# A change to a kernel

A Trainium2 kernel in raw Bass. Each change is traced through the code before it is run; then its result is given, and at the end why.

## The inputs

From the reference program:

~~~python
D_MODEL = 1024
BATCH = 1
SEQ = 1024
DEPTH = 1
DEC_BATCH = 8
DEC_SEQ = 4
PAST_LEN = 4096
PAGE_SIZE = 128
D_MIX = D_MODEL
HG_WIDTH = D_MIX // 2
HG_HEADS = 4
HG_DK = HG_WIDTH // HG_HEADS
HG_DV = HG_DK
HG_CHUNK = 64
NSA_WIDTH = D_MIX - HG_WIDTH
NSA_HEADS = 8
NSA_DK = NSA_WIDTH // NSA_HEADS
NSA_KV_HEADS = 2
NSA_GROUP = NSA_HEADS // NSA_KV_HEADS
CMP_STRIDE = 16
CMP_BLOCK = 32
CMP_PARTS = CMP_BLOCK // CMP_STRIDE
CMP_HIDDEN = 4 * NSA_DK
SLC_BLOCK = 64
SLC_TOPK = 16
WINDOW = 512
WIN_QBLOCK = 128
SLC_QBLOCK = 16
N_KV_SLOTS = 4
D_FF = 2816
CONV_W = 3
EPS = 1e-6
COL_KV = N_KV_SLOTS * NSA_KV_HEADS * NSA_DK
COL_WIN = 2 * NSA_KV_HEADS * NSA_DK
COL_GATE = 3 * NSA_HEADS
SPLITS = (HG_WIDTH, HG_WIDTH, HG_WIDTH, HG_WIDTH, NSA_WIDTH, COL_KV, COL_WIN, COL_GATE)
D_IN = 4 * HG_WIDTH + NSA_WIDTH + COL_KV + COL_WIN + COL_GATE
kernel_name = "hgrn2_nsa_convffn_hybrid_step"
_drawn_inputs = setup_inputs
def setup_inputs(seed: int = 0) -> dict:
    key = jax.random.key(seed)
    ks = jax.random.split(key, 24)
    f32 = jnp.float32
    nrm = lambda k, shape, scale=1.0: scale * jax.random.normal(k, shape, f32)
    n_pages = PAST_LEN // PAGE_SIZE
    n_used = DEC_BATCH * n_pages
    n_pool = n_used + n_used // 4
    win_len = min(WINDOW, PAST_LEN)
    page_table = jax.random.permutation(ks[3], n_pool)[:n_used].reshape(DEC_BATCH, n_pages).astype(jnp.int32)
    return {
        "x_prompt": nrm(ks[0], (BATCH, SEQ, D_MODEL)),
        "x_sample": nrm(ks[1], (DEC_BATCH, DEC_SEQ, D_MODEL)),
        "cache_nsa_kv": nrm(ks[2], (DEPTH, n_pool, PAGE_SIZE, N_KV_SLOTS, NSA_KV_HEADS, NSA_DK)),
        "cache_win_kv": nrm(ks[4], (DEPTH, DEC_BATCH, win_len, 2, NSA_KV_HEADS, NSA_DK)),
        "state_hgrn": nrm(ks[5], (DEPTH, DEC_BATCH, HG_HEADS, HG_DK, HG_DV), 0.3),
        "state_ffn_conv": nrm(ks[6], (DEPTH, DEC_BATCH, CONV_W - 1, D_FF)),
        "page_table": page_table,
        "norm1": 1.0 + nrm(ks[7], (DEPTH, D_MODEL), 0.05),
        "w_in": nrm(ks[8], (DEPTH, D_MODEL, D_IN), D_MODEL ** -0.5),
        "hg_lb_logits": nrm(ks[9], (DEPTH + 1, HG_WIDTH)),
        "hg_norm": 1.0 + nrm(ks[10], (DEPTH, HG_WIDTH), 0.05),
        "cmp_pe": nrm(ks[11], (DEPTH, 2, CMP_PARTS, CMP_STRIDE, NSA_DK), 0.5),
        "cmp_w1": nrm(ks[12], (DEPTH, 2, CMP_PARTS, CMP_STRIDE, NSA_DK, CMP_HIDDEN), (CMP_BLOCK * NSA_DK) ** -0.5),
        "cmp_w2": nrm(ks[13], (DEPTH, 2, CMP_HIDDEN, NSA_DK), CMP_HIDDEN ** -0.5),
        "w_out": nrm(ks[14], (DEPTH, D_MIX, D_MODEL), D_MIX ** -0.5),
        "norm2": 1.0 + nrm(ks[15], (DEPTH, D_MODEL), 0.05),
        "w_gate": nrm(ks[16], (DEPTH, D_MODEL, D_FF), D_MODEL ** -0.5),
        "w_val": nrm(ks[17], (DEPTH, D_MODEL, D_FF), D_MODEL ** -0.5),
        "conv_w": nrm(ks[18], (DEPTH, CONV_W, D_FF), CONV_W ** -0.5),
        "conv_b": nrm(ks[19], (DEPTH, D_FF), 0.02),
        "w_down": nrm(ks[20], (DEPTH, D_FF, D_MODEL), D_FF ** -0.5),
        "norm_f": 1.0 + nrm(ks[21], (D_MODEL,), 0.05),
    }
def setup_inputs(seed=0):
    import zlib
    import numpy as np
    out = dict(_drawn_inputs(seed))
    spreads = {}
    factors = {'conv_b': 5.743}
    for name, (base, spread) in spreads.items():
        noise = np.random.default_rng([zlib.crc32(name.encode()), seed]).standard_normal(out[name].shape)
        drawn = base * np.exp(spread * noise) if base else spread * noise
        out[name] = jnp.asarray(drawn.astype(out[name].dtype))
    for name, factor in factors.items():
        out[name] = (out[name] * factor).astype(out[name].dtype)
    return out
~~~

## The kernel

This version passes the check below. Parts that the changes do not touch are left out, as marked.

~~~python
from contextlib import ExitStack
import concourse.bass as bass
from concourse import mybir
F32 = mybir.dt.float32
F32R = mybir.dt.float32r
I32 = mybir.dt.int32
U32 = mybir.dt.uint32
ALU = mybir.AluOpType
ACT = mybir.ActivationFunctionType
AX = mybir.AxisListType
P = 128
D = 1024
KD = D // P
T = 1024
DB, DS = 8, 4
DT = DB * DS
TOK = T + DT
NT = T // P + 1
# ... lines 19 to 26 left out
FF = 2816
QW = D // 4
PW = 352
# ... lines 30 to 39 left out
class Steps:
    def __init__(self, eng, sem, base=0):
        self.eng, self.sem, self.base, self.n = eng, sem, base, 0
    def __call__(self, ins):
        self.n += 1
        ins.then_inc(self.sem, 1)
        self.eng.wait_ge(self.sem, self.base + self.n)
# ... lines 47 to 52 left out
    at = np.arange(P + DT)
# ... lines 54 to 74 left out
def project_in(nc, io, keep, scratch, consts_sb):
# ... lines 76 to 97 left out
    with ExitStack() as ctx:
        sb = lambda name, shape, dt=F32: ctx.enter_context(nc.sbuf_tensor(name, shape, dt))
        sem = lambda name: counted(ctx.enter_context(nc.semaphore(name)), consts_sb["used"][1])
# ... lines 101 to 128 left out
        xt_ready, low_added, w1H_ready = sem("p1_xt_ready"), sem("p1_low_added"), sem("p1_w1H_ready")
# ... lines 130 to 139 left out
        kept = [sem("p1_kept_dve"), sem("p1_kept_act")]
# ... lines 141 to 146 left out
        def rows(t):
            return P if t < NT - 1 else DT
        def evacuate(eng, u, kind, g, a, n0, nw, copy, gate=None, lows=None):
# ... lines 150 to 392 left out
        def _(pe):
# ... lines 394 to 404 left out
            def unit(u):
# ... lines 406 to 411 left out
                if u >= 8:
                    pe.wait_ge(kept[on_act[u - 8]], nth[u - 8])
# ... lines 414 to 438 left out
def prompt_attention(nc, io, keep, scratch, consts_sb):
# ... lines 440 to 442 left out
    NQ = T // P
# ... lines 444 to 490 left out
    with ExitStack() as ctx:
        sb = lambda name, shape, dt=F32: ctx.enter_context(nc.sbuf_tensor("a4_" + name, shape, dt))
        sem = lambda name: ctx.enter_context(nc.semaphore("p4_" + name))
# ... lines 494 to 537 left out
        def _(sp):
# ... lines 539 to 554 left out
            for a in range(NG * NQ):
# ... lines 556 to 563 left out
                if a == NQ + 4:
                    sp.wait_ge(qL_ready, R)
                    for t in range(2):
                        sp.wait_ge(oT_out[t], 16 * (NQ // 2 + 1))
                        rows = slice(t * P, t * P + P)
                        done = consts_sb["soft"][f"p5_front_in{t}"]
                        sp.dma_start(keep["o_front"][:, t, 0:HGW], scratch["o_mix"][rows, 0:HGW]).then_inc(done, 16)
                        sp.dma_start(keep["o_front"][:, t, HGW:D].rearrange("p (k c) -> p k c", k=4),
                                     scratch["o_T"][:, rows].rearrange("(k p) c -> p k c", p=P)).then_inc(done, 16)
                        sp.dma_start(keep["x_front"][:, t], io["x_prompt"][0, rows, :]).then_inc(done, 16)
            for i in range(2):
                sp.wait_ge(oT_out[i], 16 * (NG * NQ // 2))
# ... lines 576 to 661 left out
        def _(dve):
            forget(dve, consts_sb["used"][7])
            for e in range(4):
                dve.wait_ge(kH_ready, e + 1)
                at = (slice(None), e // 2, slice(512 * (e % 2), 512 * (e % 2) + 512))
                nc.vector.scalar_tensor_tensor(KT[1][:, 1][at], pt[e % 3][:].rearrange("p b c -> p (b c)"), SCALE, KT[1][:, 0][at].bitcast(F32),
                                               ALU.mult, ALU.subtract).then_inc(kL_ready, 1)
# ... lines 669 to 680 left out
            def maximum(u, b):
                s = ps[(u.fill0 + b) % 2]
                dve.wait_ge(s_ready, u.fill0 + b + 1)
                if u.kind == CMP:
# ... lines 685 to 688 left out
                    nc.vector.tensor_tensor(Pc[u.g][:, 2 * b:2 * b + 2].rearrange("p r t n -> p (r t) n"), s3,
                                            m.unsqueeze(2).to_broadcast([P, 2 * NQ, CB]), ALU.subtract).then_inc(cs_ready, 1)
# ... lines 691 to 714 left out
            def rest_of(u, k):
# ... lines 716 to 719 left out
                nc.vector.tensor_tensor(lo, src, hi.bitcast(F32), ALU.subtract).then_inc(l_ready, 1)
# ... lines 721 to 748 left out
        def _(pe):
# ... lines 750 to 800 left out
            def values(u, k):
                G = u.group0 + k
                a = u.g * NQ + u.qt
                out = acc[:]
                pe.wait_ge(l_ready, G + 1)
                if u.kind == SLC and k == 0:
                    if a == NQ:
                        pe.wait_ge(vL_ready, 2)
                    if a >= 1:
                        pe.wait_ge(half_ready, a)
                done = u.kind == WND and k == u.groups - 1
                if u.pair and done:
                    nc.tensor.matmul(out, VC[:, 0, u.g, :], PcH[:], start=False, stop=False)
                    last = nc.tensor.matmul(out, VC[:, 0, u.g, :], PcL[:], start=False, stop=True)
                else:
                    v = V2[u.g][:, u.kind - 1, u.blocks[k], :]
                    nc.tensor.matmul(out, v, PTH[:, G % 3, :], start=(u.kind == SLC and k == 0), stop=False)
                    last = nc.tensor.matmul(out, v, PTL[:, G % 3, :], start=False, stop=False)
                last.then_inc(pv_ready, 1)
                if done and not u.pair:
                    nc.tensor.matmul(out, VC[:, 1, u.g, :], PcH[:], start=False, stop=False)
                    nc.tensor.matmul(out, VC[:, 1, u.g, :], PcL[:], start=False, stop=True).then_inc(pv_ready, 1)
# ... lines 823 to 843 left out
def project_out(nc, io, keep, scratch, consts_sb):
    ident, hf = consts_sb["ident"], keep["hf"]
    with ExitStack() as ctx:
        sb = lambda name, shape: ctx.enter_context(nc.sbuf_tensor("a5_" + name, shape, F32))
        sem = lambda name: ctx.enter_context(nc.semaphore("p5_" + name))
# ... lines 849 to 857 left out
        py = [ctx.enter_context(nc.psum_tensor(f"py{i}", [P, 512], F32)) for i in range(4)]
# ... lines 859 to 862 left out
        g2_in, x1_out = sem("g2_in"), [soft["p5_x1_out0"], soft["p5_x1_out1"]]
        o_in = [sem(f"o_in{i}") for i in range(3)]
# ... lines 865 to 871 stand in the diff
        NF = FF // P
        conv = keep["conv_rows"]
# ... lines 874 to 907 left out
        def _(pool):
# ... lines 909 to 916 left out
            for t in range(NT):
                r = rows_of(t)
                pool.wait_ge(x1_ready, 2 * t + 2)
# ... lines 920 to 925 stand in the diff
        def _(act):
# ... lines 927 to 944 left out
            for t in range(NT):
# ... lines 946 to 961 left out
                if t == 5:
                    act.wait_ge(hT_kept, 10)
# ... lines 964 to 974 stand in the diff
            def rest_of_w(k):
                dve.wait_ge(wH_ready, k + 1)
                nc.vector.tensor_tensor(wL5[:, k], w5[k // 4][:, k % 4], wH5[:, k].bitcast(F32), ALU.subtract).then_inc(wL_ready, 1)
            def rest_of_o(t):
                r = rows_of(t)
                for h in range(2):
                    dve.wait_ge(oT_kept, 2 * t + h + 1)
                    low = oL[:, t % 2, 4 * h:4 * h + 4, 0:r] if t < NT - 1 else oH[:, t % 2, 4 * h:4 * h + 4, r:2 * r]
                    nc.vector.tensor_tensor(low, to[h][:, :, 0:r] if h == 0 or t == NT - 1 else o_T(t),
                                            oH[:, t % 2, 4 * h:4 * h + 4, 0:r].bitcast(F32), ALU.subtract).then_inc(oL_ready, 1)
# ... lines 985 to 994 left out
            def keep_hT(t):
                r = rows_of(t)
                for h in range(2):
                    dve.wait_ge(hT_ready, 2 * t + h + 1)
                    for c in range(2):
                        a, b = max(t * P, 528 * c), min(t * P + r, 528 * c + 528)
                        if a < b:
                            last = nc.vector.tensor_tensor(hf[:, c, 4 * h:4 * h + 4, a - 528 * c:b - 528 * c], th[h][:, :, a - t * P:b - t * P],
                                                           g2[:, 4 * h:4 * h + 4].unsqueeze(2).to_broadcast([P, 4, b - a]), ALU.mult)
# ... lines 1004 to 1011 stand in the diff
            for k in range(1, KD):
                rest_of_w(k)
            dve.wait_ge(g2_in, 16)
            for t in range(NT):
# ... lines 1016 to 1029 left out
                norm(t)
                if t >= 1:
# ... lines 1032 to 1046 stand in the diff
                return [(r, oH, wH5, k == 0, False), (r, oH, wL5, False, False), (r, oL, wH5, False, k == KD - 1)]
            if k == 0:
# ... lines 1049 to 1099 left out
M1, M6, M2, M7, M5, M4, M3 = range(7)
def feed_forward(nc, io, keep, scratch, consts_sb):
    ident = consts_sb["ident"]
    NF = FF // P
    HW = TOK // 4
# ... lines 1105 to 1107 left out
    NQ = D // QW
    NGR = NF // 2
    UNITS = NP * NQ
    PIECES = UNITS * NGR
    RING = 4
# ... lines 1113 to 1121 left out
    done_at = {x: n + 1 for n, x in enumerate(order)}
# ... lines 1123 to 1126 left out
    index = {m: n for n, m in enumerate(mats)}
    gate = lambda q: q % 2 == 0
    by_act = [x for x in order if x[1] in (M1, M6, M7) or (x[1] == M4 and gate(x[0]))]
# ... lines 1130 to 1144 stand in the diff
    for q in range(1, LAST, 2):
        pool_order += [(q, r, c) for r in (M2, M5, M3) for c in range(2)]
    pool_order += [(LAST, r, c) for c in range(2) for r in (M2, M5, M3)]
    multiplied_at = {x: n + 1 for n, x in enumerate(pool_order)}
    sums_order = [(q, r) for q in range(NF) for r in (M5, M6, M7, M3)]
    s_at = {x: n + 1 for n, x in enumerate(sums_order)}
    with ExitStack() as ctx:
        sb = lambda name, shape, dt=F32: ctx.enter_context(nc.sbuf_tensor("a6_" + name, shape, dt))
        sem = lambda name: ctx.enter_context(nc.semaphore("p6_" + name))
        U, C, cw = keep["U"], keep["C"], keep["cw"]
        tails = sb("tails", [P, NF, 2 * DB + 2])
        ss, ms, rt = sb("ss", [P, NT, NQ]), sb("ms", [P, NT]), sb("rt", [P, NT])
        with ExitStack() as views:
            view = lambda name, shape, dt=F32: views.enter_context(nc.sbuf_tensor("a6_" + name, shape, dt))
            aH02 = view("aH02", [P, NF, PW], F32R)
            view("behind_aH02", [P, 704])
            with ExitStack() as same:
                aT1 = same.enter_context(nc.sbuf_tensor("a6_aT1", [P, NF, PW], F32))
            aL1 = view("aL1", [P, NF, PW], F32R)
            aH1 = view("aH1", [P, NF, PW], F32R)
            small_tail = view("tail_tok", [2 * DB + 2, FF])
        b0c = sb("b0c", [P, 2, 2, 4, HW], F32R)
# ... lines 1167 to 1173 stand in the diff
        bset.update({(0, M4): b0c[:, 0], (0, M3): b0c[:, 1]})
        bset.update({(1, m): b1[:, m] for m in range(7)})
        BH, BL = (lambda c, m: bset[c, m][:, 0]), (lambda c, m: bset[c, m][:, 1])
        WH, WL = (lambda n: ring[n % SLOTS][:, 0]), (lambda n: ring[n % SLOTS][:, 1])
        aT = [keep["aT02"], aT1, keep["aT02"]]
        aL = [keep["aL02"], aL1, keep["aL02"]]
        aH = [aH02, aH1, aH02]
        wdraw, wdH, wdL = keep["raw"][:].rearrange("p k n -> p (k n)"), keep["wdH"], keep["wdL"]
# ... lines 1182 to 1187 stand in the diff
        w_used, ss_clear = sem("w_used"), sem("ss_clear")
        soft = consts_sb["soft"]
        wu_in = [soft[f"p6_wu_in{a}"] for a in range(2)]
        wd_in = [soft[f"p6_wd_in{i}"] for i in range(RING)]
        front_ready = [sem(f"front_in{j}") for j in range(NGR)]
        a_in = [None, soft["p6_a_in1"], soft["p6_a_in2"]]
# ... lines 1194 to 1204 left out
        def out_bank(q, r, c):
            if r in (M1, M6, M7, M4):
                return bank[(0, 6)[q % 2] + c][:, 0:HW]
            return bank[(2 if r == M2 else 4) + c][:, 0:HW]
        def part_of_w(q, r):
            k, side = {M1: (0, 0), M2: (1, 0), M4: (1, 1), M7: (0, 1), M3: (1, 0)}[r]
# ... lines 1211 to 1213 left out
        def b_source(c, m):
            k, side = {M1: (0, 0), M5: (0, 0), M6: (0, 0), M7: (0, 1), M2: (1, 0), M4: (1, 0), M3: (1, 1)}[m]
            return quarter(c, k, side)
# ... lines 1217 to 1221 left out
        def released(eng, i):
            n, g = i // NGR, i % NGR
            if g < NGR - 1:
                eng.wait_ge(w_used, (NGR - 1) * n + g + 1)
# ... lines 1226 to 1229 left out
        def next_pair(n, g):
            return (n // NQ + 1, NEXT[n % NQ, g]) if n // NQ + 1 < NP and (n % NQ, g) in NEXT else None
        prompt = lambda u, s: u[:, s:s + T]
        sample = lambda u, s: u[:, 2 + T:].rearrange("p (b t) -> p b t", b=DB)[:, :, s:s + DS]
        left = lambda c: slice(2 * HW * c, 2 * HW * c + HW)
        right = lambda c: slice(2 * HW * c + HW, 2 * HW * c + 2 * HW)
        all_split = lambda q: max(index[q, r] for r in range(7)) + 1
        @block.sync
        def _(sp):
# ... lines 1239 to 1245 stand in the diff
                sp.dma_start(raw[q % 2][:], w_up[q % 2][:, :, 2 * P * i:2 * P * i + 2 * P]).then_inc(wu_in[q % 2], 16)
            def pair_out(i, j, c=None):
                q = 2 * i + 1
                e = 1 if c is None else c
                sp.wait_ge(multiplied, multiplied_at[q, M5 if j else M3, e])
                if j:
                    sp.wait_ge(added, added_at[q, M4, e])
                at = slice(0, TOK) if c is None else slice(2 * HW * c, 2 * HW * c + 2 * HW)
                sp.dma_start(scratch["a_T"][2 * i + j][:, at], C[j][:, at]).then_inc(a_out, 16)
            def piece_in(i):
# ... lines 1256 to 1259 left out
                else:
                    sp.wait_ge(wdL_ready, i - RING + 1)
                sp.dma_start(slot(wdraw, i), w[:, 2 * g:2 * g + 2, c * QW:(c + 1) * QW]).then_inc(wd_in[i % RING], 16)
            def front_in(j):
                sp.dma_start(aT[0][:, 2 * j:2 * j + 2], scratch["a_T"][2 * j:2 * j + 2, :, 0:PW].rearrange("f p t -> p f t")).then_inc(front_ready[j], 16)
            raw_in(1)
            for q in range(1, LAST):
                raw_in(q + 1) if q + 1 <= LAST else None
                if q % 2 == 0:
                    pair_out(q // 2 - 1, 0)
                else:
                    pair_out(q // 2, 1)
            for i in range(RING):
                piece_in(i)
            sp.wait_ge(product, done_at[LAST, M7, 0])
# ... lines 1275 to 1288 stand in the diff
                    t0 = 2 * PW + P * i
                    sp.dma_start(io["y_prompt"][0, t0:t0 + P, :], rows_at(2, i)).then_inc(y_out[2], 16)
                else:
                    t0 = 2 * PW + 2 * P
                    sp.dma_start(io["y_prompt"][0, t0:T, :], keep["y_rows0"][0:T - t0, i]).then_inc(y_out[2], 16)
                    sp.dma_start(io["y_sample"].rearrange("b t d -> (b t) d"), keep["y_rows0"][T - t0:T - t0 + DT, i]).then_inc(y_out[2], 16)
            sp.wait_ge(a_out, 16 * (2 * (NGR - 1) + 4))
            sp.wait_ge(y_out[2], 64)
        @block.gpsimd
        def _(pool):
            def weight_sums(q):
                a = lambda r: part_of_w(q, r)
                if q >= 1:
                    pool.wait_ge(wu_in[q % 2], 16 * (q // 2 + 1))
                    pool.wait_ge(L_ready, index[q - 1, M5] + 1)
                    pool.wait_ge(L_ready, index[q - 1, M6] + 1)
                    pool.wait_ge(s_ready, s_at[q - 1, M3])
                else:
                    pool.wait_ge(wu_in[0], 16)
                nc.gpsimd.tensor_tensor(S[:, 0], a(M7), a(M4), ALU.add).then_inc(s_ready, 1)
                pool.wait_ge(s_ready, s_at[q, M5])
                nc.gpsimd.tensor_tensor(S[:, 1], S[:, 0], a(M1), ALU.subtract).then_inc(s_ready, 1)
                pool.wait_ge(s_ready, s_at[q, M6])
                nc.gpsimd.tensor_tensor(a(M7), a(M1), a(M7), ALU.subtract).then_inc(s_ready, 1)
            def fourth_sum(q):
                pool.wait_ge(L_ready, index[q, M2] + 1)
                pool.wait_ge(s_ready, s_at[q, M6])
                nc.gpsimd.tensor_tensor(part_of_w(q, M3), part_of_w(q, M2), S[:, 1], ALU.subtract).then_inc(s_ready, 1)
            def times_gate(q, r, c):
# ... lines 1318 to 1324 stand in the diff
                    pool.dma_start(rows_at(p, i), scratch["x1"][t0:t0 + n, :]).then_inc(x1_in[p], 16)
            def rows_out(p):
                for i, (c0, n) in enumerate(SUBS):
                    t0 = PW * p + c0
# ... lines 1329 to 1338 stand in the diff
                    for c in range(2):
                        times_gate(q - 1, M3, c)
                if not gate(q):
                    for c in range(2):
                        times_gate(q, M2, c)
                fourth_sum(q + 1)
                if not gate(q):
# ... lines 1346 to 1351 left out
            pool.wait_ge(added, len(by_dve))
            pool.wait_ge(multiplied, len(pool_order))
            rows_in(0)
            pool.wait_ge(a_out, 16 * (2 * (NGR - 1) + 4))
# ... lines 1356 to 1360 left out
            pool.wait_ge(d_ready, NQ)
# ... lines 1362 to 1370 left out
        def _(act):
            def high_of_w(n):
# ... lines 1373 to 1375 left out
                if r in (M1, M2, M4):
                    act.wait_ge(wu_in[q % 2], 16 * (q // 2 + 1))
                else:
# ... lines 1379 to 1386 stand in the diff
                    (high_of_w if what == "w" else high_of_b)(*x)
            def keep_product(q, r, c):
                act.wait_ge(product, done_at[q, r, c])
                if r == M4:
# ... lines 1391 to 1406 stand in the diff
            def high_w(i):
                if i < RING:
                    act.wait_ge(product, done_at[LAST, M5, 0])
                else:
                    released(act, i - RING)
                act.wait_ge(wd_in[i % RING], 16 * (i // RING + 1))
                nc.scalar.copy(wd_slot(wdH, i), slot(wdraw, i)).then_inc(wdH_ready, 1)
            def high_a(p, j):
                if p == 0:
# ... lines 1416 to 1422 stand in the diff
                if n == 0:
                    act.wait_ge(a_out, 16 * (2 * (NGR - 1) + 4))
# ... lines 1425 to 1428 left out
            def tail_rows(q):
                act.wait_ge(t_ready, q + 1)
                if q == 0:
                    act.wait_ge(multiplied, len(pool_order))
                n = min(4, NF - 4 * q)
                nc.scalar.copy(small_tail[:, 512 * q:512 * q + P * n], bank[4 + q % 2][0:18, 0:P * n]).then_inc(t_kept, 1)
            def squares(n):
                p, c = n // NQ, n % NQ
# ... lines 1437 to 1442 left out
            def roots(p):
# ... lines 1444 to 1455 stand in the diff
                    if (r, c) == ((M2, 1) if q < LAST else (M7, 0)):
                        gelu(q // 2, 0)
                if q == LAST and c == 1 and r in (M6, M7, M4):
                    j = (M6, M7, M4).index(r)
# ... lines 1460 to 1481 left out
        def _(dve):
            b, step = Steps(dve, b_step), Steps(dve, c_step)
            def low_of_w(n):
                dve.wait_ge(H_ready, n + 1)
# ... lines 1486 to 1501 stand in the diff
                    (low_of_w if what == "w" else low_of_b)(*x)
            def combine(q, r, c):
                dve.wait_ge(product, done_at[q, r, c])
                z = out_bank(q, r, c)
                if r == M4:
                    dve.wait_ge(g_ready, 2 * (q // 2) + 1)
                    nc.vector.tensor_tensor(C[1][:, left(c)], z, C[1][:, left(c)], ALU.mult).then_inc(added, 1)
                    return
# ... lines 1510 to 1524 stand in the diff
                step(nc.vector.tensor_copy(sample(u, 0)[:, :, 0:2], cw[:, f, 4:20].rearrange("p (b t) -> p b t", b=DB)))
                if i == 0:
                    step(nc.vector.memset(u[:, 0:2], 0.0))
                else:
                    dve.wait_ge(a_out, 16 * (2 * (i - 1) + (1 if j else 2)))
                if j:
                    dve.wait_ge(kept, kept_at[q, M4, 1])
                dve.wait_ge(added, added_at[q, M5 if j else M3, 1])
# ... lines 1533 to 1542 left out
                nc.vector.scalar_tensor_tensor(c_s, sample(u, 2), wj(2), c_s, ALU.mult, ALU.add).then_inc(c_ready, 1)
            def low_w(i):
                dve.wait_ge(wdH_ready, i + 1)
                nc.vector.tensor_tensor(wd_slot(wdL, i), slot(wdraw, i), wd_slot(wdH, i).bitcast(F32), ALU.subtract).then_inc(wdL_ready, 1)
            def low_a(p, j):
                dve.wait_ge(aH_ready, NGR * p + j + 1)
                at = slice(2 * j, 2 * j + 2)
                nc.vector.tensor_tensor(aL[p][:, at], aT[p][:, at], aH[p][:, at].bitcast(F32), ALU.subtract).then_inc(aL_ready, 1)
# ... lines 1551 to 1568 left out
            def finish(p, i):
                n = SUBS[i][1]
                if p == 0 and i == 0:
                    dve.wait_ge(nf_in, 16)
# ... lines 1573 to 1584 stand in the diff
                    conv(q // 2, 0)
                if q == LAST and c == 1 and r in (M6, M7, M4):
                    j = (M6, M7, M4).index(r)
# ... lines 1588 to 1592 left out
            for i in range(2, PIECES):
# ... lines 1594 to 1606 left out
                if n >= NQ and n % NQ == 1 and g < 3:
                    finish(n // NQ - 1, g)
# ... lines 1609 to 1613 left out
        @block.tensor
        def _(pe):
# ... lines 1616 to 1623 stand in the diff
                    pe.wait_ge(added, added_at[q - 1, M2, c])
                if r == M5 and q >= 1:
                    pe.wait_ge(added, added_at[q - 1, M3, c])
                if r in (M6, M7, M4):
                    pe.wait_ge(kept, kept_at[q, {M6: M1, M7: M6, M4: M7}[r], c])
                if r == M3:
                    pe.wait_ge(added, added_at[q, M5, c])
# ... lines 1631 to 1654 left out
            for i in range(PIECES):
# ... lines 1656 to 1658 left out
                if c == 0:
                    pe.wait_ge(aL_ready, NGR * p + g + 1)
                if i == 0:
                    pe.wait_ge(kept, kept_at[LAST - 1, M4, 1])
                if i == NGR:
                    pe.wait_ge(added, len(by_dve))
# ... lines 1665 to 1673 left out
                last.then_inc(w_used if g < NGR - 1 else d_ready, 1)
# ... lines 1675 to 1685 left out
def select(nc, io, keep, scratch, consts_sb):
# ... lines 1687 to 1690 left out
    NB = DB // 2
    ROWTOK = 16
    with ExitStack() as ctx:
        sb = lambda name, shape, dt=F32: ctx.enter_context(nc.sbuf_tensor("a5_" + name, shape, dt))
        sem = lambda name: counted(ctx.enter_context(nc.semaphore("p7_" + name)), consts_sb["used"][7])
# ... lines 1696 to 1737 left out
        NQ = T // P
# ... lines 1739 to 1744 left out
        front_in, blocks_front = consts_sb["soft"]["p7_front_in"], consts_sb["soft"]["p7_blocks_in"]
# ... lines 1746 to 1823 left out
        def _(act):
            act.wait_ge(rs_step, 1)
            nc.scalar.activation(rs[:], rs[:], ACT.Sqrt).then_inc(rs_root, 1)
            act.wait_ge(front_in, 48)
# ... lines 1828 to 2040 left out
        def _(pe):
# ... lines 2042 to 2105 left out
            def values(G, i):
                c = 4 * G + i
                pe.wait_ge(v_in[c % 3], 16 * (c // 3 + 1))
                for t in range(4):
                    for h in range(2):
                        n = 2 * (4 * i + t) + h
                        for b in range(NB):
                            r = slice(32 * b, 32 * b + 32)
                            last = nc.tensor.matmul(po[r, 0:P], PT[:, n, r], V[c % 3][:, b, h, t, :], start=(n == 0), stop=False)
                if i == 3:
                    for b in range(NB):
                        r = slice(32 * b, 32 * b + 32)
                        last = nc.tensor.matmul(po[r, 0:P], PnT[:, 0, r], vn[:, NB * G + b, 0, :], start=False, stop=True)
                last.then_inc(pv_ready, 1)
            def side_values(G):
                pe.wait_ge(pw_kept, G + 1)
                rows = [(b, slice(32 * (b % NB), 32 * (b % NB) + 32)) for b in range(NB * G, NB * G + NB)]
# ... lines 2123 to 2184 left out
def compress_and_scan(nc, io, keep, scratch, consts_sb):
# ... lines 2186 to 2195 left out
    with ExitStack() as ctx:
        sb = lambda name, shape, dt=F32: ctx.enter_context(nc.sbuf_tensor("a3_" + name, shape, dt))
        sem = lambda name: counted(ctx.enter_context(nc.semaphore("p3_" + name)), consts_sb["used"][3])
# ... lines 2199 to 2269 left out
        def rows(u):
            return P if u < DB else NCP
        def split(src, u, k, g, a):
            r = rows(u)
            s4 = src.rearrange("p (h a c) -> p h a c", h=2, a=2)[DK * g:DK * g + DK]
            return s4[:, :, a, :] if u < DB else s4[:, 0, a, 0:r]
# ... lines 2276 to 2362 left out
        def _(sp):
# ... lines 2364 to 2386 left out
            def values(j):
                u, i = j // 4, j % 4
                sp.wait_ge(x_in[j % 3], 32 * (j // 3 + 1))
                sp.dma_start(scratch["v_s"][u // 4, i, :, u % 4], X[j % 3][:, :, :, 384:512]).then_inc(v_out[j % 3], 16)
# ... lines 2391 to 2923 left out
def hybrid_step(nc, io):
    with ExitStack() as ctx:
        sb = lambda name, shape: ctx.enter_context(nc.sbuf_tensor(name, shape, F32))
        scratch = {
            "z_tok": nc.dram_tensor("z_tok", [TOK, 1816], F32).ap(),
            "q_T": nc.dram_tensor("q_T", [64, NH, TOK], F32).ap(),
            "x1": nc.dram_tensor("x1", [TOK, D], F32).ap(),
            "o_T": nc.dram_tensor("o_T", [HGW, T], F32).ap(),
            "o_mix": nc.dram_tensor("o_mix", [TOK, D], F32).ap(),
            "s_x": nc.dram_tensor("s_x", [DB, 8, 32, 512], F32).ap(),
            "v_s": nc.dram_tensor("v_s", [2, 4, P, DB // 2, 2, 4, P], F32).ap(),
            "a_T": nc.dram_tensor("a_T", [FF // P, P, TOK], F32).ap(),
            "hq": nc.dram_tensor("hq", [3, HH, P, TOK], F32).ap(),
            "kvc": nc.dram_tensor("kvc", [DB, P, 512], F32).ap(),
# ... lines 2938 to 2944 left out
        consts["soft"] = {n: ctx.enter_context(nc.semaphore(n)) for n in (
# ... lines 2946 to 3009 left out
        with ExitStack() as high:
            at = lambda stack, name, shape, dt=F32: stack.enter_context(nc.sbuf_tensor(name, shape, dt))
            HW = TOK // 4
# ... lines 3013 to 3072 left out
~~~

## The check

Each version is built for the chip and then run in the instruction-level simulator with its race detector on. The run must end, and the outputs must be finite and agree with the reference within bounds. A version can fail by a data race, a semaphore race, a deadlock, NaN or inf, wrong values, a read of memory that it has not written, or a refusal by the build. The simulator fills memory that was never written with NaN and refuses most reads of bytes that still belong to an earlier tile. The race detector takes semaphore waits and drains, with what follows from them, as order. Queue order serves between TensorE's matmuls and transposes, except in the row-tile case below; on another engine it does not order a compute instruction's write after an earlier compute instruction's read, whatever the distance. It also counts as data races, when nothing orders them, two engines on one PSUM bank and 32-partition quadrant, reads included; two matmuls from different row tiles of one tiling mode into one bank and quadrant; and two Pool instructions in which different Q7 cores both read or both write the same 16 partitions, the cores being counted from each operand's start partition. A wait on an engine's compute instruction covers its earlier compute instructions. Most reads of SBUF or PSUM bytes last written under another tensor's name are refused, padding included.

## Change 1, to the kernel above

~~~diff
--- before.py
+++ after.py
@@ -865,7 +865,8 @@
         (oT_ready, oT_kept, y_ready, x1_ready, ss_ready, ms_ready, root_ready, rstd_ready, xs_ready, hT_ready, hT_kept) = (
             sem(n) for n in ("oT_ready", "oT_kept", "y_ready", "x1_ready", "ss_ready", "ms_ready", "root_ready", "rstd_ready",
                              "xs_ready", "hT_ready", "hT_kept"))
-        low_added, bH_ready, b_step = sem("low_added"), sem("bH_ready"), sem("b_step")
+        low_added, bH_ready, bL_ready, t2_ready = sem("low_added"), sem("bH_ready"), sem("bL_ready"), sem("t2_ready")
+        b_sum, t3L_ready = sem("b_sum"), sem("t3L_ready")
         scaled = sem("scaled")
         quarter, BH, BL = keep["quarter"], keep["BH"], keep["BL"]
         rs = keep["hg_ss"]
@@ -920,6 +921,14 @@
                 pool.dma_start(scratch["x1"][t * P:t * P + r, :], x1[0:r, t % 2, :]).then_inc(x1_out[t % 2], 16)
                 if t + 3 < NT:
                     normalize(t + 3)
+                if t == 6:
+                    pool.wait_ge(bL_ready, 1)
+                    nc.gpsimd.tensor_tensor(quarter(0, 0, 0), quarter(0, 0, 1), quarter(0, 0, 0), ALU.subtract).then_inc(b_sum, 1)
+                    pool.wait_ge(b_sum, 1)
+                    nc.gpsimd.tensor_tensor(quarter(0, 0, 1), quarter(0, 1, 1), quarter(0, 0, 1), ALU.subtract).then_inc(b_sum, 1)
+                if t == 7:
+                    pool.wait_ge(bH_ready, 4)
+                    nc.gpsimd.tensor_tensor(BL(0, 3), quarter(0, 0, 1), BH(0, 3).bitcast(F32), ALU.subtract).then_inc(t3L_ready, 1)
             pool.wait_ge(x1_out[0], 16 * 5)
             pool.wait_ge(x1_out[1], 16 * 4)
         @block.scalar
@@ -964,11 +973,12 @@
                     nc.scalar.copy(BH(0, 0), quarter(0, 0, 0)).then_inc(bH_ready, 1)
                     nc.scalar.copy(BH(0, 2), quarter(0, 1, 0)).then_inc(bH_ready, 1)
                 if t == 7:
-                    act.wait_ge(b_step, 4)
+                    act.wait_ge(b_sum, 1)
                     nc.scalar.copy(BH(0, 4), quarter(0, 0, 0)).then_inc(bH_ready, 1)
+                    act.wait_ge(b_sum, 2)
                     nc.scalar.copy(BH(0, 3), quarter(0, 0, 1)).then_inc(bH_ready, 1)
                 if t == 8:
-                    act.wait_ge(b_step, 7)
+                    act.wait_ge(t2_ready, 1)
                     nc.scalar.copy(BH(0, 1), quarter(0, 0, 0)).then_inc(bH_ready, 1)
         @block.vector
         def _(dve):
@@ -1004,8 +1014,7 @@
                     last.then_inc(hT_kept, 1)
             def low_b(n, m, k, side):
                 dve.wait_ge(bH_ready, n)
-                b(nc.vector.tensor_tensor(BL(0, m), quarter(0, k, side), BH(0, m).bitcast(F32), ALU.subtract))
-            b = Steps(dve, b_step)
+                nc.vector.tensor_tensor(BL(0, m), quarter(0, k, side), BH(0, m).bitcast(F32), ALU.subtract).then_inc(bL_ready, 1)
             lows = Steps(dve, low_added)
             rest_of_w(0)
             rest_of_o(0)
@@ -1032,15 +1041,13 @@
                     keep_hT(t - 1)
                 if t == 6:
                     low_b(1, 0, 0, 0)
-                    b(nc.vector.tensor_tensor(quarter(0, 0, 0), quarter(0, 0, 1), quarter(0, 0, 0), ALU.subtract))
-                    b(nc.vector.tensor_tensor(quarter(0, 0, 1), quarter(0, 1, 1), quarter(0, 0, 1), ALU.subtract))
                     low_b(2, 2, 1, 0)
-                if t == 7:
+                if t == 8:
                     low_b(3, 4, 0, 0)
-                    low_b(4, 3, 0, 1)
-                    b(nc.vector.tensor_tensor(quarter(0, 0, 0), quarter(0, 1, 1), quarter(0, 0, 0), ALU.subtract))
+                    dve.wait_ge(bL_ready, 3)
+                    nc.vector.tensor_tensor(quarter(0, 0, 0), quarter(0, 1, 1), quarter(0, 0, 0), ALU.subtract).then_inc(t2_ready, 1)
+            keep_hT(NT - 1)
             low_b(5, 1, 0, 0)
-            keep_hT(NT - 1)
         def products(t, k):
             r = rows_of(t)
             if t < NT - 1:
@@ -1130,15 +1137,20 @@
     by_dve = [x for x in order if x[1] in (M2, M5, M3) or (x[1] == M4 and not gate(x[0]))]
     kept_at = {x: n + 1 for n, x in enumerate(by_act)}
     added_at = {x: n + 1 for n, x in enumerate(by_dve)}
-    head = {None: [("w", 0), ("w", 1), ("b", 0, M3)], (0, M1, 0): [("b", 0, M4), ("w", 2)], (0, M2, 0): [("w", 3), ("w", 4), ("b", 1, M1)],
-            (0, M6, 0): [("w", 5), ("b", 1, M2)], (0, M5, 0): [("b", 1, M5)], (0, M7, 0): [("b", 1, M6)], (0, M4, 0): [("b", 1, M7)],
-            (0, M1, 1): [("b", 1, M4)], (0, M2, 1): [("b", 1, M3)], (0, M6, 1): [("w", 6), ("w", 7)], (0, M5, 1): [("w", 8)],
-            (0, M7, 1): [("w", 9), ("w", 10)], (0, M4, 1): [("w", 11), ("w", 12)]}
-    b_order = [x[1:] for items in head.values() for x in items if x[0] == "b"]
-    b_at = {x: n + 1 for n, x in enumerate(b_order)}
-    def ahead(x):
-        if x is None or x[0] == 0 and x in head:
+    head_act = {None: [("w", 0), ("w", 1), ("b", 0, M3)], (0, M1, 0): [("w", 2), ("w", 3), ("w", 4), ("b", 1, M1)],
+                (0, M6, 0): [("b", 0, M4), ("w", 5), ("b", 1, M3)], (0, M7, 0): [("b", 1, M2), ("b", 1, M5)],
+                (0, M4, 0): [("b", 1, M6), ("b", 1, M7)], (0, M1, 1): [("b", 1, M4)], (0, M6, 1): [("w", 6), ("w", 7)],
+                (0, M5, 1): [("w", 8)], (0, M7, 1): [("w", 9), ("w", 10)], (0, M4, 1): [("w", 11), ("w", 12)]}
+    head_dve = {None: [("w", 0), ("w", 1), ("w", 2), ("w", 3), ("w", 4), ("b", 1, M1), ("b", 0, M4), ("w", 5)],
+                (0, M2, 0): [("b", 1, M2)], (0, M5, 0): [("b", 1, M5)], (0, M4, 0): [("b", 1, M6), ("b", 1, M7), ("b", 1, M4)],
+                (0, M6, 1): [("w", 6), ("w", 7)], (0, M5, 1): [("w", 8)], (0, M7, 1): [("w", 9), ("w", 10)], (0, M4, 1): [("w", 11), ("w", 12)]}
+    bH_at = {x[1:]: n + 1 for n, x in enumerate([x for items in head_act.values() for x in items if x[0] == "b"])}
+    bL_at = {x[1:]: n + 1 for n, x in enumerate([x for items in head_dve.values() for x in items if x[0] == "b"])}
+    def ahead(x, head):
+        if x in head:
             return head[x]
+        if x[0] == 0:
+            return []
         n = index[x[0], x[1]] + SLOTS
         return [("w", n)] if x[2] == 1 and n < len(mats) else []
     pool_order = []
@@ -1167,7 +1179,7 @@
         b1 = sb("b1", [P, 7, 2, 4, HW], F32R)
         ring = keep["ring"] + [sb(f"ring{i}", [P, 2, 4, P], F32R) for i in range(4, SLOTS)]
         S = sb("S", [P, 2, 4, P])
-        mt = sb("mt", [P, 3, 2, HW])
+        mt = sb("mt", [P, 2, 3, 2, HW])
         raw = [keep["raw"], keep["raw1"]]
         quarter = keep["quarter"]
         bset = dict(keep["b"])
@@ -1182,6 +1194,7 @@
         bank = [ctx.enter_context(nc.psum_tensor(f"f{i}", [P, 512], F32)) for i in range(8)]
         product, H_ready, L_ready, bH_ready, bL_ready, b_step = (sem(n) for n in (
             "product", "H_ready", "L_ready", "bH_ready", "bL_ready", "b_step"))
+        pool_sum, poolL_ready = sem("pool_sum"), sem("poolL_ready")
         s_ready, kept, added, multiplied, c_step, c_ready, g_ready, a_out = (sem(n) for n in (
             "s_ready", "kept", "added", "multiplied", "c_step", "c_ready", "g_ready", "a_out"))
         wdH_ready, wdL_ready, aH_ready, aL_ready = (sem(n) for n in ("wdH_ready", "wdL_ready", "aH_ready", "aL_ready"))
@@ -1239,7 +1252,8 @@
             w_up = [io[w][0].rearrange("(k p) n -> p k n", p=P) for w in ("w_gate", "w_val")]
             def raw_in(q):
                 if q == 1:
-                    sp.wait_ge(bL_ready, max(b_at[0, M3], b_at[0, M4]))
+                    sp.wait_ge(bL_ready, bL_at[0, M4])
+                    sp.wait_ge(poolL_ready, 1)
                 else:
                     sp.wait_ge(L_ready, all_split(q - 2))
                 i = q // 2
@@ -1275,14 +1289,15 @@
             sp.wait_ge(a_out, 16 * 2 * (NGR - 1))
             for j in range(NGR - 1):
                 front_in(j)
-            for c in range(2):
-                for j in (1, 0):
-                    pair_out(NGR - 1, j, c)
-                if c == 0:
-                    sp.wait_ge(a_out, 16 * 2 * NGR)
-                    front_in(NGR - 1)
+            for j in (1, 0):
+                pair_out(NGR - 1, j, 0)
+            sp.wait_ge(a_out, 16 * 2 * NGR)
+            front_in(NGR - 1)
             for i in range(RING, PIECES):
                 piece_in(i)
+                if i == RING + 3:
+                    for j in (1, 0):
+                        pair_out(NGR - 1, j, 1)
             for i in range(len(SUBS)):
                 sp.wait_ge(out_ready, 6 + i + 1)
                 if i < 2:
@@ -1318,7 +1333,7 @@
                 j, m, at = {M2: (0, 0, left(c)), M5: (1, 2, right(c)), M3: (0, 1, right(c))}[r]
                 pool.wait_ge(g_ready, 2 * (q // 2) + (1 if j else 2))
                 pool.wait_ge(added, added_at[q, r, c])
-                nc.gpsimd.tensor_tensor(C[j][:, at], C[j][:, at], mt[:, m, c], ALU.mult).then_inc(multiplied, 1)
+                nc.gpsimd.tensor_tensor(C[j][:, at], C[j][:, at], mt[:, q % 2, m, c], ALU.mult).then_inc(multiplied, 1)
             def rows_in(p):
                 for i, (c0, n) in enumerate(SUBS):
                     t0 = PW * p + c0
@@ -1329,10 +1344,27 @@
                     pool.wait_ge(out_ready, 3 * p + i + 1)
                     pool.dma_start(io["y_prompt"][0, t0:t0 + n, :], rows_at(p, i)).then_inc(y_out[p], 16)
             def part_in(p):
-                pool.dma_start(aT[p][:], scratch["a_T"][:, :, PW * p:PW * p + PW].rearrange("f p t -> p f t")).then_inc(a_in[p], 16)
-            for q in range(2):
-                weight_sums(q)
-                fourth_sum(q)
+                for j in range(NGR):
+                    pool.wait_ge(w_used, (6 if p == 1 else NQ * (NGR - 1) + 1) + j)
+                    pool.dma_start(aT[p][:, 2 * j:2 * j + 2], scratch["a_T"][2 * j:2 * j + 2, :, PW * p:PW * p + PW].rearrange("f p t -> p f t")
+                                   ).then_inc(a_in[p], 16)
+            def block_sum(out, x, y):
+                nc.gpsimd.tensor_tensor(out, x, y, ALU.subtract).then_inc(pool_sum, 1)
+            def low_of_last(c):
+                pool.wait_ge(bH_ready, bH_at[c, M3])
+                nc.gpsimd.tensor_tensor(BL(c, M3), b_source(c, M3), BH(c, M3).bitcast(F32), ALU.subtract).then_inc(poolL_ready, 1)
+            weight_sums(0)
+            block_sum(quarter(0, 1, 0), quarter(0, 1, 0), quarter(0, 0, 0))
+            low_of_last(0)
+            fourth_sum(0)
+            pool.wait_ge(b_step, 1)
+            block_sum(quarter(1, 0, 1), quarter(1, 1, 1), quarter(1, 0, 1))
+            pool.wait_ge(b_step, 2)
+            pool.wait_ge(bL_ready, bL_at[1, M2])
+            block_sum(quarter(1, 1, 0), quarter(1, 1, 0), quarter(1, 0, 0))
+            low_of_last(1)
+            weight_sums(1)
+            fourth_sum(1)
             for q in range(1, LAST):
                 weight_sums(q + 1)
                 if q >= 2 and not gate(q - 1):
@@ -1379,8 +1411,10 @@
                     act.wait_ge(s_ready, s_at[q, r])
                 nc.scalar.copy(WH(n), w_source(q, r)).then_inc(H_ready, 1)
             def high_of_b(c, m):
-                if (c, m) in ((0, M4), (1, M5), (1, M6), (1, M7), (1, M4)):
-                    act.wait_ge(b_step, {(0, M4): 1, (1, M5): 2, (1, M7): 3, (1, M6): 4, (1, M4): 5}[c, m])
+                if (c, m) in ((1, M5), (1, M6)):
+                    act.wait_ge(b_step, {M5: 1, M6: 2}[m])
+                if (c, m) in ((0, M4), (1, M7), (1, M4)):
+                    act.wait_ge(pool_sum, {(0, M4): 1, (1, M7): 2, (1, M4): 3}[c, m])
                 nc.scalar.copy(BH(c, m), b_source(c, m)).then_inc(bH_ready, 1)
             def split(items):
                 for what, *x in items:
@@ -1391,16 +1425,17 @@
                     if q >= 2:
                         act.wait_ge(c_ready, q - 1)
                     else:
-                        act.wait_ge(bL_ready, max(b_at[0, M3], b_at[0, M4]))
+                        act.wait_ge(bL_ready, bL_at[0, M4])
+                        act.wait_ge(poolL_ready, 1)
                     nc.scalar.copy(U[1][:, 2 + 2 * HW * c:2 + 2 * HW * c + HW], out_bank(q, r, c)).then_inc(kept, 1)
                     return
                 m, before = {M1: (0, M2), M6: (1, M3), M7: (2, M5)}[r]
-                if q >= 1:
-                    if gate(q - 1):
-                        act.wait_ge(added, added_at[q - 1, before, c])
+                if q >= 2:
+                    if gate(q):
+                        act.wait_ge(added, added_at[q - 2, before, c])
                     else:
-                        act.wait_ge(multiplied, multiplied_at[q - 1, before, c])
-                nc.scalar.copy(mt[:, m, c], out_bank(q, r, c)).then_inc(kept, 1)
+                        act.wait_ge(multiplied, multiplied_at[q - 2, before, c])
+                nc.scalar.copy(mt[:, q % 2, m, c], out_bank(q, r, c)).then_inc(kept, 1)
             def gelu(i, j):
                 act.wait_ge(c_ready, 2 * i + (1 if j else 2))
                 nc.scalar.activation(C[j][:], C[j][:], ACT.Gelu_apprx_tanh).then_inc(g_ready, 1)
@@ -1416,7 +1451,7 @@
                     act.wait_ge(front_ready[j], 16)
                     act.wait_ge(product, done_at[LAST, M3, 0 if j < 6 else 1])
                 else:
-                    act.wait_ge(a_in[p], 16)
+                    act.wait_ge(a_in[p], 16 * NGR)
                 nc.scalar.copy(aH[p][:, 2 * j:2 * j + 2], aT[p][:, 2 * j:2 * j + 2]).then_inc(aH_ready, 1)
             def results(n):
                 act.wait_ge(d_ready, n + 1)
@@ -1444,12 +1479,12 @@
                 act.wait_ge(ms_ready, p + 1)
                 nc.scalar.activation(rt[:, 3 * p:3 * p + 3], ms[:, 3 * p:3 * p + 3], ACT.Sqrt).then_inc(root_ready, 1)
             act.wait_ge(wu_in[0], 16)
-            split(head[None])
+            split(head_act[None])
             for x in order:
                 q, r, c = x
                 if x in kept_at:
                     keep_product(*x)
-                split(ahead(x))
+                split(ahead(x, head_act))
                 if q >= 1 and not gate(q):
                     if (r, c) == ((M1, 1) if q < LAST else (M1, 0)):
                         gelu(q // 2, 1)
@@ -1486,16 +1521,13 @@
                 nc.vector.tensor_tensor(WL(n), w_source(*mats[n]), WH(n).bitcast(F32), ALU.subtract).then_inc(L_ready, 1)
             def low_of_b(c, m):
                 less = lambda out, x, y: b(nc.vector.tensor_tensor(out, x, y, ALU.subtract))
-                if (c, m) == (0, M4):
-                    less(quarter(0, 1, 0), quarter(0, 1, 0), quarter(0, 0, 0))
-                if (c, m) == (1, M4):
-                    less(quarter(1, 1, 0), quarter(1, 1, 0), quarter(1, 0, 0))
-                dve.wait_ge(bH_ready, b_at[c, m])
+                dve.wait_ge(bH_ready, bH_at[c, m])
                 nc.vector.tensor_tensor(BL(c, m), b_source(c, m), BH(c, m).bitcast(F32), ALU.subtract).then_inc(bL_ready, 1)
                 if (c, m) == (1, M1):
+                    dve.wait_ge(bL_ready, bL_at[c, m])
                     less(quarter(1, 0, 0), quarter(1, 0, 1), quarter(1, 0, 0))
-                    less(quarter(1, 0, 1), quarter(1, 1, 1), quarter(1, 0, 1))
                 if (c, m) == (1, M5):
+                    dve.wait_ge(bL_ready, bL_at[c, m])
                     less(quarter(1, 0, 0), quarter(1, 1, 1), quarter(1, 0, 0))
             def split(items):
                 for what, *x in items:
@@ -1510,15 +1542,16 @@
                 m, of, j, at = {M2: (0, M1, 0, left(c)), M5: (2, M7, 1, right(c)), M3: (1, M6, 0, right(c))}[r]
                 dve.wait_ge(kept, kept_at[q, of, c])
                 if not gate(q):
-                    nc.vector.tensor_tensor(mt[:, m, c], z, mt[:, m, c], ALU.add).then_inc(added, 1)
+                    nc.vector.tensor_tensor(mt[:, q % 2, m, c], z, mt[:, q % 2, m, c], ALU.add).then_inc(added, 1)
                     return
                 if q == 0:
-                    dve.wait_ge(bL_ready, max(b_at[0, M3], b_at[0, M4]))
+                    dve.wait_ge(bL_ready, bL_at[0, M4])
+                    dve.wait_ge(poolL_ready, 1)
                 n = min(HW, T - at.start)
-                last = nc.vector.tensor_tensor(U[j][:, 2 + at.start:2 + at.start + n], z[:, 0:n], mt[:, m, c, 0:n], ALU.add)
+                last = nc.vector.tensor_tensor(U[j][:, 2 + at.start:2 + at.start + n], z[:, 0:n], mt[:, q % 2, m, c, 0:n], ALU.add)
                 if n < HW:
                     rows = lambda v: v[:, n:HW].rearrange("p (b t) -> p b t", b=DB)
-                    last = nc.vector.tensor_tensor(sample(U[j], 2), rows(z), rows(mt[:, m, c]), ALU.add)
+                    last = nc.vector.tensor_tensor(sample(U[j], 2), rows(z), rows(mt[:, q % 2, m, c]), ALU.add)
                 last.then_inc(added, 1)
             def conv(i, j):
                 f, q, u = 2 * i + j, 2 * i, U[j]
@@ -1573,12 +1606,12 @@
                 dve.wait_ge(root_step, p + 1)
                 y = rows_at(p, i)
                 nc.vector.scalar_tensor_tensor(y, y, rt[0:n, 3 * p + i:3 * p + i + 1], normf[0:n], ALU.mult, ALU.mult).then_inc(out_ready, 1)
-            split(head[None])
+            split(head_dve[None])
             for x in order:
                 q, r, c = x
                 if x in added_at:
                     combine(*x)
-                split(ahead(x))
+                split(ahead(x, head_dve))
                 if gate(q) and (r, c) == (M4, 1):
                     conv(q // 2, 1)
                 if gate(q) and (r, c) == (M3, 1):
@@ -1616,8 +1649,10 @@
             def one_product(q, r, c):
                 n = index[q, r]
                 pe.wait_ge(L_ready, n + 1)
-                if q == 0 and (c, r) in b_at:
-                    pe.wait_ge(bL_ready, b_at[c, r])
+                if q == 0 and (c, r) in bL_at:
+                    pe.wait_ge(bL_ready, bL_at[c, r])
+                if q == 0 and r == M3:
+                    pe.wait_ge(poolL_ready, c + 1)
                 if r == M1 and q >= 2:
                     pe.wait_ge(*((kept, kept_at[q - 2, M4, c]) if gate(q) else (added, added_at[q - 2, M4, c])))
                 if r == M2 and q >= 1:
~~~

### Trace

1. Hunks in order.
 - 865: `project_out` drops `b_step` and gains `bL_ready`, `t2_ready`, `b_sum`, `t3L_ready`.
 - 920: Pool forms two block sums on `quarter(0, 0, *)` at t=6 and `BL(0, 3)` at t=7.
 - 964: the ACT wait at t=7 becomes two, on `b_sum`, and the one at t=8 goes to `t2_ready`.
 - 1004, 1032: DVE drops two sums and one low part. `low_b(3...)` moves to t=8 and `low_b(5...)` goes behind `keep_hT(NT - 1)`.
 - 1130: `head` becomes `head_act` and `head_dve`, and `b_at` becomes `bH_at` and `bL_at`.
 - 1167: `mt` doubles. 1182: adds `pool_sum`, `poolL_ready`.
 - 1239, 1391: first writers over old chunk-0 bytes wait on both low counters.
 - 1275: the c=1 `pair_out` pair moves behind `piece_in(7)`.
 - 1318, 1329: `times_gate` index; `part_in` in 11 DMAs; Pool block sums and `low_of_last`.
 - 1379-1606: matching ACT and DVE changes. 1616: PE waits.

2. Is `quarter(0, 0, 0)` free when Pool overwrites it at t=6? ACT copied it into `BH(0, 0)` (bH_ready 1). DVE waits for that and reads it in `low_b(1...)`, which gives bL_ready 1, and Pool waits for 1. The second Pool sum writes `quarter(0, 0, 1)`, which the first reads; `pool.wait_ge(b_sum, 1)` closes it. Both come after ACT's hT_kept 10, which is tiles 0 to 4, so tokens 0..527 are present. The operands are SBUF, which Pool can reach.

3. The rest of that chain. ACT at t=7 takes b_sum 1, `BH(0, 4)` (3), b_sum 2, `BH(0, 3)` (4). Pool at t=7 waits 4 and writes `BL(0, 3)`. DVE at t=8 waits 3, writes `BL(0, 4)`, waits bL_ready 3 and overwrites `quarter(0, 0, 0)`. Its earlier readers are ACT (bH 3) and its own low part, both waited. ACT takes t2_ready 1 and makes `BH(0, 1)` (5), for which `low_b(5...)` waits. Values: M5 = q001-q000, M7 = q011-q001, M6 = q011-M5, as before.

4. Can this phase lock up? Pool's `normalize(t + 3)` ends at t=5, so the t=6 wait holds back nothing of that kind, and tile 6's x1 DMA is issued before it. DVE reaches `low_b(1...)` without b_sum. ACT t=7 needs b_sum 2 from Pool t=6, DVE t=8 needs bH 3 from ACT t=7, and ACT t=8 needs `t2_ready`, issued before `keep_hT(8)`. There is no cycle. Other users of the removed `b`, if any, would sit in left-out lines.

5. Feed-forward tables. The `order` line is left out, but the passing `head` only counts correctly in the sequence M1, M2, M6, M5, M7, M4 for c=0, then c=1, with M3 later: w6 is split only at (0,M6,1). ACT counts: (0,M3)=1, (1,M1)=2, (0,M4)=3, (1,M3)=4, (1,M2)=5, (1,M5)=6, (1,M6)=7, (1,M7)=8, (1,M4)=9. DVE counts: (1,M1)=1, (0,M4)=2, (1,M2)=3, (1,M5)=4, (1,M6)=5, (1,M7)=6, (1,M4)=7. Execution follows both, and weights stay 0,1,2... on both engines.

6. Does DVE, now doing w2..w5 and two blocks before its first `combine`, lock up? ACT gives w2..w4 and (1,M1) after product (0,M1,0), which needs L_ready 1. (0,M4) and w5 come after product (0,M6,0), needing L_ready 3 and kept M1; DVE has issued w2 by then. (0,M4) also needs pool_sum 1, which Pool gives after `weight_sums(0)`. It closes.

7. DVE at (0,M2,0) waits bH 5, which ACT gives after product (0,M7,0). That needs L_ready 5 and kept M6, and no `added` at q=0. At (0,M5,0) it waits bH 6, for which ACT needs b_step 1, already given. At (0,M4,0) it waits up to 9: ACT must pass product (0,M1,1), which needs only bL 1, and pool_sum 3, which needs b_step 2 and bL 3. Both precede. PE's c=1 waits 1, 3, 5, 4, 6, 7 and poolL 2 are all met.

8. Are the chunk-1 sums ordered? Pool writes q101 after b_step 1, the DVE instruction that read it; ACT's M7 waits pool_sum 2. DVE rewrites q100 after bL 4 (and bH 6). Pool reads it after b_step 2 and rewrites q110 after bL 3, so M2's H and L readers are done. `low_of_last(1)` reads q111, which nobody writes. PE takes poolL 2 before M3, c=1. Every edge is a semaphore wait.

9. Pool now reads chunk 1 late. Could `conv(0, 1)` at (0,M4,1) write over those bytes if `C` lies there? DVE first does w9 at (0,M7,1): H_ready 10 needs ACT, which waits s_ready of (1,M6), issued by Pool in `weight_sums(1)` after `low_of_last(1)`. That orders it. The chunk-0 bytes are guarded by bL_at[0,M4]=2 and poolL 1 in SP, ACT and DVE; Pool's q010 sum precedes its poolL increment.

10. `mt[:, q % 2]`: at q=2 ACT waits added_at[0,...]; at q=3 multiplied_at[1,...]; at q=21 multiplied_at[19,...]. The consumer of q-2 is the last user of that half: DVE for even q, Pool for odd. q=0 and q=1 use fresh halves. `combine` and `times_gate` index by the same q.

11. Space. `mt` grows 6336 B. After the views close, b0c 16896 + b1 59136 + three ring slots 12288 + S 4096 + mt 12672 = 105088. The views peaked at 30976+2816+30976+30976+11264 = 107008, `aT1` and `aL1` sharing an address. These named tensors stay inside the views' peak; later allocations in left-out lines cannot be added. If the allocator reuses the views' bytes in order, the new `mt` bytes fall under `small_tail`. Its writer waits `multiplied, len(pool_order)`, behind all `mt` readers.

12. Deferred `pair_out(..., 1)`. `front_in(NGR - 1)` waits 16*22, and exactly 20+2 DMAs have been issued then. SP's pieces 4..7 need wdL_ready 1..4. Low parts 0..3 need first-ring pieces, products of LAST and the first `front_in` loads, none of which is behind the deferred pair. The full count 16*24 is awaited by Pool before the part loads and by ACT in the n == 0 branch of unit results; piece 7 needs neither. C's reader is thus still covered.

13. `part_in`. a_in totals 16*11, and ACT waits for `16 * NGR`, the full sum, so shared increments do no harm. p=1 waits w_used 6..16 (last is unit 1, g=5); p=2 waits 41..51 (last is unit 5, g=0). w_used 6 means PE has finished every product, so b1 under `aT1` is free. 41+j lies past unit 3's use of pair j, so p=0 reads are over, even if `aL02` shares bytes.

14. Could ACT ask for part 1 before unit 1, g=5 is finished, while PE needs ACT's later `high_w`? That depends on `NEXT` and the ACT loop, which are left out. It would be a deadlock if `NEXT` begins before unit 1, g=5. The printed lines do not show that.

15. Weighing. No fault follows from the printed lines. The riskiest access is Pool's in-place rewriting of `quarter(1, *, *)` between ACT and DVE readers, closed by `pool.wait_ge(b_step, 2)` and `pool.wait_ge(bL_ready, bL_at[1, M2])`. The remaining risks are the `part_in` pacing against the hidden `NEXT`, then space. The forecast is a pass.

Verdict before the run: it passes the check (chance of passing: 77 in 100).

### Result

The version deadlocked.

~~~text
DeadlockException: Deadlock detected!
simulate(): machine quiescent with 8 timeline(s) still parked — deadlock:
  Core 0: DVE is stuck at I-22734 (TensorTensor, kernel.py:1521): p6_H_ready (Sem175) is 153 and must be >= 154. Everything found on this core that adds to it has run; ACT I-20895 (TensorCopy, kernel.py:1412) is the last in program order.
  Core 0: PE is stuck at I-27386 (EventSemaphore, just before kernel.py:1669): p6_L_ready (Sem174) is 152 and must be >= 153. DVE I-22734 (TensorTensor, kernel.py:1521) would add 1, but DVE is stuck at it.
  Core 0: ACT is stuck at I-20908 (Activation, kernel.py:1441): p6_c_ready (Sem141) is 21 and must be >= 22. DVE I-22751 (TensorScalarPtr, kernel.py:1576) would add 1, but comes 10 instructions after I-22734, where DVE is stuck.
  Core 0: SP is stuck at I-19129 (EventSemaphore, just before kernel.py:1268): p6_multiplied (Sem139) is 60 and must be >= 62. PL I-19860 (TensorTensor, kernel.py:1336) would add 1, but comes 1 instruction after I-19859, where PL is stuck; 5 more instructions would add to it.
  Core 0: PL is stuck at I-19859 (EventSemaphore, just before kernel.py:1336): p6_g_ready (Sem142) is 21 and must be >= 22. ACT I-20908 (Activation, kernel.py:1441) would add 1, but ACT is stuck at it.
~~~

## Trying a fix

DVE waits for `H_ready` 154, but all ACT copies that add to it have run and gave 153. There are 22 x 7 = 154 weight blocks, so `low_of_w(153)` is the wait, and ACT has left out one block. `L_ready` at 152 shows that DVE left out one before it too. The old `ahead` gave an item of q = 0 outside `head` the general rule; at (0, M3, 1) that was block `index[0, M3] + SLOTS`. The change's `if x[0] == 0: return []` drops it, since neither head table has an M3 key. Later counts then stand one low, and PE, ACT, Pool and SP stop behind DVE. The repair must give both engines that block once, at its old place. Exempting M3 in the shared `ahead` does so without guessing an index; removing the return would duplicate blocks that the split tables place elsewhere.

~~~diff
--- before.py
+++ after.py
@@ -1150,5 +1150,5 @@
         if x in head:
             return head[x]
-        if x[0] == 0:
+        if x[0] == 0 and x[1] != M3:
             return []
         n = index[x[0], x[1]] + SLOTS
~~~

Both engines should now make 154 weight splits in one order, so `H_ready` and `L_ready` match `index` again and the wait for 154 is met. (0, M3, 0) still returns nothing, because its c is 0. No space or semaphore is added. The restored block may need a Pool sum, which Pool reaches from earlier L counts. The main risk is a second fault in the down projection, which the deadlock hid: the paced `part_in` against the left-out `NEXT`. A pass is more likely. Chance of passing: 80 in 100.

The patched version passed the check.

The run confirms that the missing block was the fault, and the `part_in` pacing named as a risk did not fail the check; the patched version was not run on a chip. The patch is a cure: ACT and DVE again split all the blocks that the waits count. It adds no wait and gives up no overlap and no part of the change. An entry for (0, M3, 1) in both head tables, naming block `index[0, M3] + SLOTS`, would yield the same items; it was not run. No run tested the change's other hunks alone.

## Why change 1 failed

The deciding rule comes from the code: for each engine, the head table and the rule in `ahead` must together yield each block once, because every wait takes a block's index as a count. Before the change the test `x[0] == 0 and x in head` protected this, as products absent from the table fell through. By the code's own counts the missing increment does not exist, so a chip would hang too (not run).

The trace in hindsight. Step 5 went wrong: "weights stay 0,1,2... on both engines". It listed the block counts entry by entry, but for the weights it assumed that the stream continued after the head tables. It had placed M3 later than the other products and never evaluated `ahead((0, M3, 1), ...)`. Step 15 built on it, so "No fault follows from the printed lines" was false too: the diff itself shows the old fall-through at (0, M3, 1) replaced by an empty list.

The printed code shows the gap. Both tables end with `("w", 11), ("w", 12)` at (0, M4, 1), and M3 is a key of neither. With (1, M1) ahead of (0, M3) in `order` and `SLOTS` 7 (the lines that set them are left out), (1, M1, 1) gives w13, the missing item is w14, and (1, M6, 1) goes on with w15.

Steps 6 and 7 looked for a lock-up only around the q=0 products, before the missing item matters. The `part_in` pacing that step 14 left open, and the space of step 11, are unchanged in the patched version and did not fail there.

To carry over. When a change rewrites a prefetch table together with the fallback that continues it, list every item that table plus fallback yield across the seam, and compare the total with the last `n + 1` awaited, here 154.
